# A change to a kernel

A Trainium2 kernel in raw Bass. Each change is traced through the code before it is run; then its result is given, and at the end why.

## The inputs

From the reference program:

~~~python
D_MODEL = 2048
BATCH = 1
SEQ = 256
DEPTH = 1
DEC_BATCH = 8
DEC_SEQ = 1
PAST_LEN = 2048
PAGE_SIZE = 128
A_HEADS = 12
A_HD = 64
A_W = A_HEADS * A_HD
BRANCHES = ((128, 1), (512, 4), (2048, 16))
MAX_WIN = max(w for w, _ in BRANCHES)
A_SCALE = A_HD ** -0.5
NUM_BUCKETS = 32
MAX_DISTANCE = MAX_WIN
POOL_WINDOWS = (2, 4, 8, 16)
POOL_G = len(POOL_WINDOWS)
POOL_W = D_MODEL - A_W
POOL_C = POOL_W // POOL_G
POOL_HIST = max(POOL_WINDOWS) - 1
IN_W = 3 * A_W + POOL_W
N_MEM = 256
X_HEADS = 4
X_HD = 128
X_W = X_HEADS * X_HD
X_SCALE = X_HD ** -0.5
N_GROUPS = 4
E_PER_GROUP = 8
N_EXPERTS = N_GROUPS * E_PER_GROUP
TOP_K = 2
D_EXPERT = 512
MOE_BLOCK = 128
EPS = 1e-6
kernel_name = "hymba_dilated_pool_hmoe_step"
~~~

The reference program's inputs, by name, type and shape:

~~~text
x_prompt: float32 [1, 256, 2048]
x_sample: float32 [8, 1, 2048]
cache_win_k: float32 [1, 8, 2048, 12, 64]
cache_win_v: float32 [1, 8, 2048, 12, 64]
state_pool: float32 [1, 8, 15, 1280]
cache_mem_k: float32 [1, 8, 256, 4, 128]
cache_mem_v: float32 [1, 8, 256, 4, 128]
mem_prompt: float32 [1, 256, 2048]
rel_bias: float32 [32, 12]
norm_mix_g: float32 [1, 2048]
w_in: float32 [1, 2048, 3584]
q_norm_g: float32 [1, 64]
k_norm_g: float32 [1, 64]
pool_w: float32 [1, 4, 320, 320]
pool_scale: float32 [1, 1280]
w_out: float32 [1, 2048, 2048]
norm_cross_g: float32 [1, 2048]
norm_mem_g: float32 [1, 2048]
w_cq: float32 [1, 2048, 512]
w_ck: float32 [1, 2048, 512]
w_cv: float32 [1, 2048, 512]
cq_norm_g: float32 [1, 128]
ck_norm_g: float32 [1, 128]
w_co: float32 [1, 512, 2048]
norm_ffn_g: float32 [1, 2048]
w_rg: float32 [1, 2048, 4]
b_rg: float32 [1, 4]
w_re: float32 [1, 2048, 32]
b_re: float32 [1, 32]
w_e_gate: float32 [1, 32, 2048, 512]
w_e_up: float32 [1, 32, 2048, 512]
w_e_down: float32 [1, 32, 512, 2048]
~~~

## The kernel

This version passes the check below. Parts that the changes do not touch are left out, as marked.

~~~python
from contextlib import ExitStack
import math
import numpy as np
import concourse.bass as bass
from concourse import mybir
F32 = mybir.dt.float32
I32 = mybir.dt.int32
U32 = mybir.dt.uint32
ALU = mybir.AluOpType
ACT = mybir.ActivationFunctionType
AX = mybir.AxisListType
P = 128
D = 2048
KT = D // P
SEQ = 256
PT = SEQ // P
NB = 8
TOK = SEQ + NB
TC = SEQ + 32
# ... lines 20 to 27 left out
WB = 2048
NM = 256
XH, XD = 4, 128
XW = XH * XD
NG, EG = 4, 8
NE = NG * EG
# ... lines 34 to 36 left out
BLK = 32
# ... lines 38 to 40 left out
BRANCHES = ((128, 1), (512, 4), (2048, 16))
# ... lines 42 to 47 left out
def bias_columns(dist):
    dist = np.asarray(dist)
    out = np.zeros((NBUCKET + 1, len(dist)), np.float32)
    for c, d in enumerate(dist):
        mult = sum(1 for w, s in BRANCHES if 0 <= d <= w and d % s == 0)
# ... lines 53 to 58 left out
DEC_ROWS = (P, 97, 96)
DEC_OFF = (0, P, P + 97)
NDEC = sum(DEC_ROWS)
# ... lines 62 to 107 left out
def hybrid_decoder_layer(nc, a):
    with ExitStack() as ctx:
# ... lines 110 to 114 left out
        xs_dram = nc.dram_tensor("moe_in", (NBLK * BLK, D), F32, kind="Internal").ap()
        ys_dram = nc.dram_tensor("moe_out", (NBLK * BLK, D), F32, kind="Internal").ap()
        ring = sb("ring", [P, 3, 8192])
        x3 = sb("x3", [P, 3, D])
        hT = sb("hT", [P, KT, TC])
# ... lines 120 to 126 left out
        psm = sb("psm", [P, 2, NDEC])
# ... lines 128 to 134 left out
        st = sb("st", [P, 152])
# ... lines 136 to 140 left out
        hmT = slot2[:, 0:KT * NM].rearrange("p (k t) -> p k t", k=KT)
# ... lines 142 to 145 left out
        qkt_flat = qkT[:].rearrange("p a h t -> p (a h t)")
        rb = psm[:, 0, 0:H]
        rbs = psm[:, 0, 16:144].rearrange("p (i h) -> p i h", i=4)
# ... lines 149 to 154 left out
        zf = z[:].rearrange("p t n -> p (t n)")
        CK, CV, IN0 = 0, 1, 2
        POOLW = IN0 + NCH
        WOUT = POOLW + 1
        CQ, CO = WOUT + 4, WOUT + 5
# ... lines 160 to 175 left out
        memr = zf[:, 0:2 * D].rearrange("p (t n) -> p t n", t=2)
# ... lines 177 to 179 left out
        xq = zf[:, 0:3 * XW].rearrange("p (t n) -> p t n", t=3)
        xqT = zf[:, 1536:1536 + XH * SEQ].rearrange("p (h t) -> p h t", h=XH)
        xsq = zf[:, 2560:2560 + XW]
        oT = slot2[:, 0:XH * TC].rearrange("p (h t) -> p h t", h=XH)
        xprb = slot2[:, 1152:2176].rearrange("p (b j) -> p b j", b=2)
        xprT = slot2[:, 2176:3200].rearrange("p (b j) -> p b j", b=2)
        xkv = [zf[:, lo:lo + 2 * XW].rearrange("p (t n) -> p t n", t=2) for lo in (3072, 4096, 5120, 7168, 8192)]
# ... lines 187 to 189 left out
        xn = zf[:, 0:3 * D].rearrange("p (t n) -> p t n", t=3)
        M0 = 3 * D
        ffn_dump = zf[:, M0 + 900:M0 + 900 + D]
# ... lines 193 to 203 left out
        const_landed, x_landed = sem("const_landed"), sem("x_landed")
        w_landed = [sem("w_landed0"), sem("w_landed1")]
        v_filled, v_freed = sem("v_filled"), sem("v_freed")
        a_filled, a_freed = sem("a_filled"), sem("a_freed")
        dve_seq = sem("dve_seq")
        squared, mean_ready, root_ready, diag_ready = sem("squared"), sem("mean_ready"), sem("root_ready"), sem("diag_ready")
        zeros_ready, pads_ready = sem("zeros_ready"), sem("pads_ready")
# ... lines 211 to 213 left out
        keys_stored, rows_stored, stored = sem("keys_stored"), sem("rows_stored"), sem("stored")
# ... lines 215 to 220 left out
        keys_used, vals_used = sem("keys_used"), sem("vals_used")
# ... lines 222 to 225 left out
        xn_ready, exp_in, exp_out = sem("xn_ready"), sem("exp_in"), sem("exp_out")
# ... lines 227 to 243 left out
        def piece_landed(eng, i):
            n = i // 2 + 1
            if i % 2 == POOLW % 2 and i >= POOLW:
                n += POOL_DMAS - 1
            eng.wait_ge(w_landed[i % 2], 16 * n)
# ... lines 249 to 257 left out
        V_PRE = V_MK + 1 + 12
        QUERIES = {4: (0, 1, 2), 5: (3, 4, 5), 6: (6, 7)}
        V_QUERY = {4: 2 * 2, 5: 2 * 5, 6: 2 * 8}
# ... lines 261 to 267 stand in the diff
                eng.wait_ge(v_filled, V_MK + i)
            elif i < POOLW:
                n = i - IN0
                eng.wait_ge(v_filled, V_PRE + n + 1 + (FLIPS if n > 1 else 0) + V_QUERY.get(n, 0))
            elif i == POOLW:
                eng.wait_ge(a_filled, A_DEC - 1)
            elif i < CQ:
                eng.wait_ge(v_filled, V_WOUT - 12 + 3 * (i - WOUT + 1))
            else:
                eng.wait_ge(v_filled, {CQ: V_CQ, CO: V_CO}[i])
# ... lines 278 to 281 left out
        def xkv_ready(eng, j):
            eng.wait_ge(xkv_landed[j % XKVB], 16 * (j // XKVB + 1))
# ... lines 284 to 287 left out
        def _(sp):
            def big(i):
                if i >= 2:
                    piece_used(sp, i - 2)
                done = w_landed[i % 2]
                if IN0 <= i < POOLW:
                    n = i - IN0
                    src = a["w_in"][0][:, 512 * n:512 * n + 512].rearrange("(p k) n -> p k n", k=KT)
                elif i == POOLW:
                    g2 = a["pool_w"][0]
                    for c in range(2):
                        sp.dma_start(pw[:, 0:8, :].rearrange("p (g c) d -> p g c d", c=2)[:, :, c],
                                     g2[:, c * P:c * P + P, :].rearrange("g p d -> p g d")).then_inc(done, 16)
                    for o in range(2):
                        sp.dma_start(pw[64 * o:64 * o + 64, 8:10, :],
                                     g2[o:PG:2, 2 * P:PC, :].rearrange("g p d -> p g d")).then_inc(done, 16)
                    return
                elif WOUT <= i < CQ:
                    n = i - WOUT
                    src = a["w_out"][0][:, 512 * n:512 * n + 512].rearrange("(k p) n -> p k n", p=P)
                elif i < CO:
                    w = {CK: "w_ck", CV: "w_cv", CQ: "w_cq"}[i]
                    src = a[w][0].rearrange("(p k) n -> p k n", k=KT)
                else:
                    src = a["w_co"][0].rearrange("(k p) n -> p k n", p=P)
                    sp.dma_start(ring[:, i % 2, :].rearrange("p (k n) -> p k n", k=XH), src).then_inc(done, 16)
# ... lines 314 to 322 stand in the diff
                             (poolsc[:].rearrange("p a g b -> p (a g b)"), cc("pools")), (sel[:], cc("sel"))):
# ... lines 324 to 330 stand in the diff
                sp.dma_start(gqk[:, i, :], a[g].to_broadcast([P, HD])).then_inc(const_landed, 16)
            for i, g in enumerate(("cq_norm_g", "ck_norm_g")):
# ... lines 333 to 338 stand in the diff
            sp.wait_ge(brow_stored, 16)
            sp.dma_start(hankel.rearrange("p (h j) -> p h j", h=H),
                         bass.AP(tensor=bias_dram.tensor, offset=0, ap=[[1, P], [384, H], [1, SEQ]]))\
                .then_inc(bias_landed, 16)
            big(IN0)
# ... lines 344 to 346 left out
            for i in range(IN0 + 1, IN0 + 6):
                big(i)
            sp.wait_ge(qk_normed, 3)
            for dst, src in ((a["win_k_prompt"][0, 0].rearrange("(t p) h e -> p t (h e)", p=P), z[:, 0:2, AW:2 * AW]),
                             (a["win_k_sample"][0, :, WB - 1].rearrange("b h e -> b (h e)"), z[0:NB, 2, AW:2 * AW])):
                sp.dma_start(dst, src).then_inc(keys_stored, 16)
            for i in range(IN0 + 6, POOLW + 1):
                big(i)
            piece_used(sp, POOLW - 2)
            sp.dma_start(state[0:NB * HIST, :], a["state_pool"][0].rearrange("b s n -> (b s) n")).then_inc(state_landed, 16)
            sp.wait_ge(a_freed, A_MEM + 2 * NCH)
            sp.wait_ge(v_freed, V_IN)
            for dst, src in ((a["win_v_prompt"][0, 0].rearrange("(t p) h e -> p t (h e)", p=P), z[:, 0:2, 2 * AW:3 * AW]),
                             (a["win_v_sample"][0, :, WB - 1].rearrange("b h e -> b (h e)"), z[0:NB, 2, 2 * AW:3 * AW]),
                             (a["pool_prompt"][0, 0], z[P - HIST:P, 1, 3 * AW:IN_W]),
                             (a["pool_sample"][0, :, HIST - 1], z[0:NB, 2, 3 * AW:IN_W])):
                sp.dma_start(dst, src).then_inc(rows_stored, 16)
# ... lines 364 to 369 stand in the diff
                    sp.wait_ge(mem_stored, 2 * 16)
                    sp.dma_start(mv, a["mem_v_prompt"][0, 0].rearrange("(t p) h e -> p t (h e)", p=P)).then_inc(mv_landed, 16)
                    for w, lo, n in (("w_rg", 0, NG), ("w_re", NG, NE)):
                        sp.dma_start(wr[:, :, lo:lo + n], a[w][0].rearrange("(p k) n -> p k n", k=KT)).then_inc(router_landed, 16)
                    for w, lo, n in (("b_rg", 0, NG), ("b_re", NG, NE)):
                        sp.dma_start(b36[lo:lo + n, :], a[w][0].rearrange("(n o) -> n o", o=1)).then_inc(router_landed, 16)
            def expert_weights(i, e):
                first = isinstance(i, int)
                for half in range(2):
                    if first:
# ... lines 380 to 400 left out
            for t in range(3):
                sp.wait_ge(x_final, t + 1)
                if t < 2:
                    sp.dma_start(a["y_prompt"][0, t * P:(t + 1) * P, :], x3[:, t, :]).then_inc(stored, 16)
                else:
                    sp.dma_start(a["y_sample"][:, 0], x3[0:NB, 2, :]).then_inc(stored, 16)
            sp.wait_ge(stored, 3 * 16)
            sp.wait_ge(copied, (2 * NB + 1) * 16)
            sp.wait_ge(keys_stored, 2 * 16)
            sp.wait_ge(rows_stored, 4 * 16)
            sp.wait_ge(mem_stored, 2 * 16)
        @block.gpsimd
        def _(pool):
            pool.wait_ge(zeros_ready, 2)
            piece_used(pool, CK)
            pool.dma_start(xs_dram.rearrange("(p r) n -> p (r n)", p=P).rearrange("p (r n) -> p r n", n=512),
                           zero_row.unsqueeze(1).to_broadcast([P, NBLK * BLK // P * D // 512, 512])).then_inc(xs_zeroed, 16)
            def cache_copy(i):
                b, kv = i // 2, i % 2
                src = a[("cache_win_k", "cache_win_v")[kv]][0, b, 1:WB].rearrange("s h e -> (s h e)")
                dst = a[("win_k_sample", "win_v_sample")[kv]][0, b, 0:WB - 1].rearrange("s h e -> (s h e)")
                pool.dma_start(dst.rearrange("(p f) -> p f", p=96), src.rearrange("(p f) -> p f", p=96)).then_inc(copied, 16)
# ... lines 423 to 441 left out
            pool.wait_ge(a_freed, A_MEM + 2 * NCH)
            for b in range(NB):
                if b == 2:
# ... lines 445 to 448 left out
                    pool.wait_ge(a_freed, A_ATT)
                if b >= 3:
                    pool.wait_ge(vals_used, b - 2)
                window_rows(1, b, vbuf[b % 3], val_landed[b % 3])
            pool.dma_start(a["pool_sample"][0, :, 0:HIST - 1], a["state_pool"][0, :, 1:HIST]).then_inc(copied, 16)
            pool.wait_ge(a_freed, A_DEC)
# ... lines 455 to 458 left out
            for j in range(2 * NB):
# ... lines 460 to 464 left out
                if j >= XKVB:
                    if j - XKVB < NB:
                        pool.wait_ge(keys_used, NB + j - XKVB + 1)
                    else:
                        pool.wait_ge(vals_used, j - XKVB + 1)
                c = a[("cache_mem_k", "cache_mem_v")[kv]][0, b].rearrange("(t p) h e -> p t (h e)", p=P)
                pool.dma_start(xkv[j % XKVB], c).then_inc(xkv_landed[j % XKVB], 16)
# ... lines 472 to 474 left out
            pool.wait_ge(xn_ready, 3)
            pool.wait_ge(slots_ready, 1)
            for s in range(2):
                for t in range(3):
                    n = P if t < 2 else NB
                    pool.indirect_dma_start(xs_dram[:, :], bass.IndirectOffsetOnAxis(ap=slot_i[0:n, s, t:t + 1], axis=0),
                                            xn[0:n, t, :], None).then_inc(scattered, 16)
            pool.wait_ge(scattered, 6 * 16)
            def block_rows(i):
                if not isinstance(i, int):
                    pool.wait_ge(xt_filled, i)
                rows = xs_dram[0:BLK] if isinstance(i, int) else xs_dram[bass.ds(i * BLK, BLK)]
                for c in range(4):
                    pool.dma_start(xe[32 * c:32 * c + 32, :], rows[:, 512 * c:512 * c + 512]).then_inc(xe_landed, 16)
# ... lines 489 to 510 left out
        def _(pe):
            nv = na = nd = 0
            mm = nc.tensor.matmul
            def vbank():
                nonlocal nv
                if nv >= 4:
                    pe.wait_ge(v_freed, nv - 3)
                nv += 1
                return VB[(nv - 1) % 4]
            def abank():
                nonlocal na
                if na >= 4:
                    pe.wait_ge(a_freed, na - 3)
                na += 1
                return AB[(na - 1) % 4]
# ... lines 526 to 536 stand in the diff
                        for k in range(4):
                            last = mm(bk[:, P * k:P * k + P], cols[:, 4 * j + k, :], dg[:, t, :], start=True, stop=True)
                        last.then_inc(v_filled, 1)
            def project(xT, w, nk, tile, bk, filled):
                for k in range(nk):
                    last = mm(bk[:, :], xT[:, k, tile * P:tile * P + P], w[:, k, :], start=(k == 0), stop=(k == nk - 1))
                last.then_inc(filled, 1)
            def project_sample(xT, w, nk, bk, filled):
                for k in range(nk):
                    for c in range(4):
                        last = mm(bk[32 * c:32 * c + 32, 0:P], xT[:, k, SEQ:TC], w[:, k, P * c:P * c + P],
                                  start=(k == 0), stop=(k == nk - 1))
                last.then_inc(filled, 1)
            pe.wait_ge(const_landed, 16 * N_CONST)
            pe.wait_ge(zeros_ready, 2)
            bk = vbank()
            mm(bk[0:H, 0:384], rb[0:33], ohp[0:33, :], start=True, stop=True).then_inc(v_filled, 1)
# ... lines 554 to 566 stand in the diff
                for j in range(2):
                    for t in range(2):
                        last = nc.tensor.transpose(bk[:, P * (2 * j + t):P * (2 * j + t) + P],
# ... lines 570 to 572 left out
            def query_row(rows, lo, n, b):
                bk = vbank()
                mm(bk[:, 0:n], ident[0:NB, b:b + 1].to_broadcast([NB, P]), rows[0:NB, 2, lo:lo + n], start=True, stop=True)\
                    .then_inc(v_filled, 1)
            for n in range(NCH):
# ... lines 578 to 593 left out
                if n == 1:
                    pe.wait_ge(bias_landed, 16)
                    for f in range(FLIPS):
                        mm(vbank()[:, :], flip, hankel[:, 512 * f:512 * f + 512], start=True, stop=True)\
                            .then_inc(v_filled, 1)
            def turn_scores(tiles, offs, base):
                pe.wait_ge(keys_used, NB * (base + 1))
                for hf in range(2):
# ... lines 602 to 604 left out
                    last.then_inc(v_filled, 1)
            def turn_probs(tiles, offs, base):
                for hf in range(2):
                    pe.wait_ge(s_probs, 2 * base + hf + 1)
                    bk = abank()
                    for t, n in enumerate(tiles):
# ... lines 611 to 619 left out
                            last = nc.tensor.transpose(bk[:, P * (2 * j + t):P * (2 * j + t) + P],
                                                       z[:, t, s * AW + P * (pair + j):s * AW + P * (pair + j) + P], ident[:])
                    last.then_inc(a_filled, 1)
# ... lines 623 to 631 stand in the diff
                        turn(s - 1)
                    if s >= 2:
                        value(s - 2)
            probs_seen = 0
            turned = {}
            def score_win(h):
                r = slice(64 * (h % 2), 64 * (h % 2) + 64)
                bk = vbank()
                mm(bk[:, 0:P], qkT[r, 0, h // 2, 0:P], qkT[r, 1, h // 2, 0:P], start=True, stop=True)
                mm(bk[:, P:3 * P], qkT[r, 0, h // 2, P:SEQ], qkT[r, 1, h // 2, :], start=True, stop=True)\
                    .then_inc(v_filled, 1)
# ... lines 643 to 648 left out
            def value_win(h):
                pe.wait_ge(a_freed, turned[h])
# ... lines 651 to 685 left out
            def values_of(b, tiles, widths, buf, banks):
# ... lines 687 to 691 left out
                if i < 3:
                    last.then_inc(vals_used, 1)
                else:
                    last.then_inc(v_filled, len(banks))
            def own_heads(masked_rows, ktiles):
                pe.wait_ge(v_freed, nv)
                bk = abank()
                for k in range(ktiles):
                    last = mm(bk[:, 4 * k:4 * k + 4], masked_rows[:, P * k:P * k + P], sel[:], start=True, stop=True)
                    if k == 0:
                        last.then_inc(vals_used, 1)
# ... lines 703 to 709 left out
            pe.wait_ge(a_freed, A_ATT + 2)
            for b in range(NB):
# ... lines 712 to 718 left out
                if b == 3:
                    pe.wait_ge(a_freed, na)
# ... lines 721 to 726 left out
            all_emptied()
            for i in range(WOUT, WOUT + 4):
                piece_landed(pe, i)
# ... lines 730 to 736 stand in the diff
            project_sample(hT, wk(CQ), KT, abank(), a_filled)
            project(hT, wk(CQ), KT, 1, vbank(), v_filled)
            pe.wait_ge(xq_normed, 3)
            for pair in range(2):
                bk = abank()
                for j in range(2):
                    for t in range(2):
                        last = nc.tensor.transpose(bk[:, P * (2 * j + t):P * (2 * j + t) + P],
                                                   xq[:, t, P * (2 * pair + j):P * (2 * pair + j) + P], ident[:])
                last.then_inc(a_filled, 1)
            all_emptied()
            def score_mem(h):
                bk = vbank()
                for t in range(2):
                    last = mm(bk[:, NM * t:NM * t + NM], xqT[:, h, P * t:P * t + P], mkT[:, h, :], start=True, stop=True)
                last.then_inc(v_filled, 1)
            def turn_mem(h):
                bk = abank()
                for m in range(2):
                    for t in range(2):
                        last = nc.tensor.transpose(bk[:, SEQ * m + P * t:SEQ * m + P * t + P],
                                                   xprb[:, h % 2, NM * t + P * m:NM * t + P * m + P], ident[:])
                last.then_inc(a_filled, 1)
                turned[h] = na
            def value_mem(h):
                if h == 0:
                    pe.wait_ge(mv_landed, 16)
                pe.wait_ge(a_freed, turned[h])
                bk = abank()
                for m in range(2):
                    last = mm(bk[:, 0:SEQ], mv[:, m, XD * h:XD * h + XD], xprT[:, h % 2, SEQ * m:SEQ * m + SEQ],
# ... lines 768 to 776 stand in the diff
                if b % 4 == 0:
                    banks = [vbank()]
                xkv_ready(pe, NB + b)
                values_of(b, (P, P), ((0, XW),), xkv[(NB + b) % XKVB], banks)
# ... lines 781 to 794 stand in the diff
            for k in range(KT):
                last = mm(bk[0:36, 0:TOK], wr[:, k, :], hT[:, k, 0:TOK], start=(k == 0), stop=(k == KT - 1))
            last.then_inc(v_filled, 1)
            pe.wait_ge(v_freed, nv)
            bk = vbank()
# ... lines 800 to 802 left out
            last.then_inc(v_filled, 1)
            pe.wait_ge(pairs_ready, 1)
            bk = vbank()
            pairs, before = rt[:, 0:96], rt[:, 96:224]
            mm(bk[:, 0:128], ones, before, start=True, stop=False)
            mm(bk[:, 0:96], tri[:], pairs, start=False, stop=True).then_inc(v_filled, 1)
            pe.wait_ge(over_cols_ready, 1)
            bk = vbank()
            mm(bk[:, 0:NE], ones[0:NE, :], rt[0:NE, 224:256], start=True, stop=True).then_inc(v_filled, 1)
            all_emptied()
            def expert(i):
                first = isinstance(i, int)
# ... lines 815 to 854 left out
        def _(act):
            na = nroot = nsq = 0
            def filled():
                nonlocal na
                na += 1
                act.wait_ge(a_filled, na)
                return AB[(na - 1) % 4]
            def freed(ins):
                ins.then_inc(a_freed, 1)
            def norm_squares(rows, tiles, dump, col):
                nonlocal nroot, nsq
                for t in range(tiles):
                    if t:
                        act.wait_ge(squared, nsq)
                    nsq += 1
                    nc.scalar.activation(dump, rows[:, t, :], ACT.Square, accum_out=st[:, col + t:col + t + 1])\
                        .then_inc(squared, 1)
                roots(st[:, col + 3:col + 3 + tiles], st[:, col + 6:col + 6 + tiles])
            def roots(src, dst):
                nonlocal nroot
                nroot += 1
                act.wait_ge(mean_ready, nroot)
                nc.scalar.activation(dst, src, ACT.Sqrt).then_inc(root_ready, 1)
            def head_squares(rows, t, n, width, dump, heads):
                nonlocal nsq
                nsq += 1
                nc.scalar.activation(dump[0:n, 0:width], rows[0:n, t, 0:width], ACT.Square).then_inc(squared, 1)
# ... lines 882 to 888 left out
            act.wait_ge(x_landed, 32)
            act.wait_ge(squared, nsq)
            norm_squares(x3, 3, norm_dump, 0)
            freed(nc.scalar.copy(mk[:, 0, :], filled()[:, :]))
            act.wait_ge(a_freed, na)
            act.wait_ge(v_freed, V_MK)
# ... lines 895 to 901 left out
            for n in range(NCH):
                if n == 3:
                    act.wait_ge(a_freed, na)
                    act.wait_ge(v_freed, V_PRE + 3 + FLIPS)
# ... lines 906 to 916 left out
            def sample_exps(base, width):
                for hf in range(2):
                    act.wait_ge(s_biased, 2 * base + hf + 1)
                    nc.scalar.activation(psm[:, hf, 0:width], psm[:, hf, 0:width], ACT.Exp, bias=st[:, 112 + hf:113 + hf],
                                         accum_out=st[:, 114 + hf:115 + hf]).then_inc(s_exped, 1)
            sample_exps(0, NDEC)
            heads_done = 0
            def attend(nh, parts, probs, turn, value):
                nonlocal heads_done
                for s in range(nh + 2):
                    if s < nh:
# ... lines 928 to 930 left out
                        for j, (lo, hi) in enumerate(parts):
                            last = nc.scalar.activation(probs[:, s % 2, lo:hi], probs[:, s % 2, lo:hi], ACT.Exp,
                                                        bias=st[:, 96 + q + j:97 + q + j],
                                                        accum_out=st[:, 104 + q + j:105 + q + j])
# ... lines 935 to 948 left out
            def probs_back(tiles):
                for hf in range(2):
                    bk = filled()
                    for t, n in enumerate(tiles):
                        last = nc.scalar.copy(s_in[0:n, t, hf, :], bk[0:n, P * t:P * t + P])
                    freed(last)
            def sample_out(dst, kts, hf):
                bk = filled()
                freed(nc.scalar.copy(dst[:, 0:kts, SEQ + 4 * hf:SEQ + 4 * hf + 4],
# ... lines 958 to 961 left out
            for kt in range(10):
                pool_map(kt)
# ... lines 964 to 972 stand in the diff
            act.wait_ge(v_freed, V_CQ)
            for t in range(3):
                if t:
                    act.wait_ge(xq_normed, t)
                head_squares(xq, t, P if t < 2 else NB, XW, xsq, XH)
            act.wait_ge(xq_normed, 3)
            for pair in range(2):
# ... lines 980 to 991 stand in the diff
            nc.scalar.activation(rt[:, 1312:1315], rt[:, 1312:1315], ACT.Exp).then_inc(exp_out, 1)
            def expert(i):
                first = isinstance(i, int)
# ... lines 995 to 999 left out
                if not first:
# ... lines 1001 to 1003 left out
                rows = ys_dram[0:BLK] if first else ys_dram[bass.ds(i * BLK, BLK)]
                for c in range(4):
                    act.dma_start(rows[:, 512 * c:512 * c + 512], yo[32 * c:32 * c + 32, :]).then_inc(y_stored, 16)
# ... lines 1007 to 1014 left out
        def _(dve):
            nv = nseq = nroot = nsq = 0
            V = nc.vector
            def filled():
                nonlocal nv
                nv += 1
                dve.wait_ge(v_filled, nv)
                return VB[(nv - 1) % 4]
            def link(ins):
                nonlocal nseq
                nseq += 1
                ins.then_inc(dve_seq, 1)
                dve.wait_ge(dve_seq, nseq)
            def mean_root(sums, mean, root, inv, n):
                nonlocal nroot
                V.tensor_scalar(mean, sums, 1.0 / n, EPS, ALU.mult, ALU.add).then_inc(mean_ready, 1)
# ... lines 1031 to 1046 stand in the diff
                        V.tensor_tensor(dst[:, 4 * j:4 * j + 4, P * t:P * t + n], src,
                                        gT[:, gain, 4 * j:4 * j + 4].unsqueeze(2).to_broadcast([P, 4, n]), ALU.mult)\
                            .then_inc(v_freed, 1)
            def head_norm(rows, t, n, heads, width, squares, gain, done):
                nonlocal nsq
                nsq += 1
                dve.wait_ge(squared, nsq)
                sm, mean, root, inv = (st[0:n, c:c + heads] for c in (128, 32, 64, 128))
                link(V.tensor_reduce(sm, squares[0:n, 0:heads * width].rearrange("p (h e) -> p h e", h=heads), AX.X, ALU.add))
                mean_root(sm, mean, root, inv, width)
                r3 = rows[0:n, t, 0:heads * width].rearrange("p (h e) -> p h e", h=heads)
                link(V.tensor_tensor(r3, r3, inv.unsqueeze(2).to_broadcast([n, heads, width]), ALU.mult))
                gs = [gain[0:n, g, :].unsqueeze(1) for g in (range(2) if heads == 2 * H else done[1])]
# ... lines 1060 to 1064 left out
            def sample_scores(buf, b, tiles, widths, heads_of, width):
                hf, i = b // 4, b % 4
                rows = buf[b % len(buf)]
                for (lo, n) in widths:
                    src = rows[:, :, lo:lo + n]
                    V.tensor_tensor(src, src, filled()[:, 0:n].unsqueeze(1).to_broadcast([P, tiles, n]), ALU.mult)\
                        .then_inc(v_freed, 1)
                dve.wait_ge(v_freed, nv)
                V.tensor_reduce(s_in[:, 0:tiles, hf, 32 * i:32 * i + heads_of],
                                rows.rearrange("p t (h e) -> p t h e", e=width), AX.X, ALU.add).then_inc(keys_used, 1)
            def sample_softmax(base, width, scale, rows):
                for hf in range(2):
                    bk = filled()
                    if rows is not None:
                        V.scalar_tensor_tensor(out=psm[:, hf, 0:width], in0=bk[:, 0:width], scalar=scale, in1=rows,
                                               op0=ALU.mult, op1=ALU.add).then_inc(v_freed, 1)
                    else:
                        V.tensor_scalar(psm[:, hf, 0:width], bk[:, 0:width], scale, None, ALU.mult).then_inc(v_freed, 1)
# ... lines 1083 to 1088 stand in the diff
                    V.tensor_scalar(psm[:, hf, 0:width], psm[:, hf, 0:width], st[:, 122 + hf:123 + hf], None, ALU.mult)\
                        .then_inc(s_probs, 1)
            V.memset(rbs[0:32].rearrange("p i h -> p (i h)"), 0.0)
            V.memset(x3[:, 2, :], 0.0).then_inc(zeros_ready, 1)
            V.memset(s_in[:].rearrange("p a b c -> p (a b c)"), 0.0)
            V.memset(rb[32:33], 1.0)
            link(V.memset(rbs[32:33].rearrange("p i h -> p (i h)"), 1.0))
            dve.nop().then_inc(zeros_ready, 1)
# ... lines 1097 to 1105 stand in the diff
            for t in range(2):
                head_norm(mk, t, P, XH, XD, msq, gxx, (mk_normed, (1,)))
            V.tensor_copy(mv[:, 1, :], filled()[:, :]).then_inc(v_freed, 1)
# ... lines 1109 to 1115 stand in the diff
            V.memset(kbuf[1][96:P, 1:3], 0.0).then_inc(pads_ready, 1)
            for i in range(NCH):
                queries = iter(QUERIES.get(i, ()))
                def next_scores():
                    for b in queries:
                        key_ready(dve, b)
                        sample_scores(kbuf, b, 3, ((0, 512), (512, 256)), H, HD)
# ... lines 1123 to 1127 left out
                V.tensor_copy(z[:, 1, 512 * i:512 * i + 512], filled()[:, :]).then_inc(v_freed, 1)
                next_scores()
                for n in range(FLIPS if i == 1 else 0):
                    V.tensor_copy(bias_flat[:, 512 * n:512 * n + 512], filled()[:, :]).then_inc(v_freed, 1)
                if i == 2:
                    dve.wait_ge(v_freed, nv)
                    dve.wait_ge(a_freed, A_MEM + 2 * 3)
                    for t in range(3):
                        head_norm(z, t, P if t < 2 else NB, 2 * H, HD, sq, gqk, (qk_normed, None))
            assert nv == V_IN
# ... lines 1138 to 1143 stand in the diff
                for s in range(nh + 1):
                    if s < nh:
                        bk = filled()
                        if s >= 2:
                            dve.wait_ge(a_freed, a_before + turn_job(s - 2) + 1)
                        enter(s, bk)
                        dve.wait_ge(v_freed, nv)
                        q = 4 * (s % 2)
                        for j, (lo, hi) in enumerate(parts):
                            last = V.tensor_reduce(st[:, 116 + j:117 + j], probs[:, s % 2, lo:hi], AX.X, ALU.max)
                        link(last)
                        V.tensor_scalar(st[:, 96 + q:98 + q], st[:, 116:118], -1.0, None, ALU.mult).then_inc(biased, 1)
# ... lines 1156 to 1167 left out
            def enter_win(h, bk):
                V.scalar_tensor_tensor(out=prb[:, h % 2, 0:P], in0=bk[:, 0:P], scalar=HD ** -0.5, in1=bias[:, h, P:SEQ],
                                       op0=ALU.mult, op1=ALU.add)
                V.scalar_tensor_tensor(out=prb[:, h % 2, P:3 * P], in0=bk[:, P:3 * P], scalar=HD ** -0.5, in1=bias[:, h, :],
                                       op0=ALU.mult, op1=ALU.add).then_inc(v_freed, 1)
            dve.wait_ge(keys_stored, 2 * 16)
            dve.wait_ge(a_freed, A_QKT)
            attend(H, ((0, P), (P, 3 * P)), prb, enter_win, A_QKT)
            def sample_mask(widths, out, m, a_before):
                for hf in range(2):
                    if hf:
                        dve.wait_ge(a_freed, a_before + 1)
                    for j, (lo, n) in enumerate(widths):
                        last = V.tensor_tensor(out[:, lo:lo + n], filled()[:, 0:n], m[:, lo:lo + n], ALU.mult)
# ... lines 1182 to 1203 stand in the diff
            for t in range(3):
                head_norm(xq, t, P if t < 2 else NB, XH, XD, xsq, gxx, (xq_normed, (0,)))
# ... lines 1206 to 1227 stand in the diff
            L36 = R(260, 36)
            pen, le, eq, c1, oh1, oh2 = R(370, 4), R(384, NE), R(480, NE), R(576, NE), R(672, NE), R(768, NE)
            lg2, ohg, m1, m2, cm = R(1300, 4), R(864, 4), R(880, 1), R(884, 1), R(888, 1)
# ... lines 1231 to 1233 left out
            base = moec[:, NE:2 * NE].unsqueeze(1).to_broadcast([P, 3, NE])
# ... lines 1235 to 1242 left out
            dve.nop().then_inc(v_freed, 1)
# ... lines 1244 to 1275 left out
            TT(before[:, 3 * NE:4 * NE], before[:, 2 * NE:3 * NE], pairs[:, 2, :], ALU.add).then_inc(pairs_ready, 1)
# ... lines 1277 to 1289 left out
            V.tensor_scalar(rt[0:NE, 224:256], tri[0:NE, 0:NE], cm[0:NE, 0, :], None, ALU.mult).then_inc(over_cols_ready, 1)
# ... lines 1291 to 1310 left out
            dve.nop().then_inc(v_freed, 2)
            dve.nop().then_inc(slots_ready, 1)
            def expert(i):
                first = isinstance(i, int)
# ... lines 1315 to 1317 left out
                V.tensor_tensor(XT.rearrange("p j (c s) -> p j c s", c=4), pb[0][:, :].rearrange("p (j c s) -> p j c s", j=4, c=4),
                                gT[:, 3, :].rearrange("p (c j) -> p j c", j=4).unsqueeze(3).to_broadcast([P, 4, 4, 32]),
                                ALU.mult).then_inc(xt_ready, 1)
                dve.wait_ge(gate_exp, i + 1)
                V.tensor_scalar(gd, ge, 1.0, None, ALU.add).then_inc(hid_seq, 1)
# ... lines 1323 to 1325 left out
                V.tensor_tensor(gd, pb[1][:, 0:P], gr, ALU.mult).then_inc(hid_seq, 1)
                dve.wait_ge(hid_seq, 3 * i + 3)
                V.tensor_tensor(hid, pb[1][:, P:2 * P], gd, ALU.mult).then_inc(hid_ready, 1)
# ... lines 1329 to 1369 left out
~~~

## The check

Each version is built for the chip and then run in the instruction-level simulator with its race detector on. The run must end, and the outputs must be finite and agree with the reference within bounds. A version can fail by a data race, a semaphore race, a deadlock, NaN or inf, wrong values, a read of memory that it has not written, or a refusal by the build. The simulator fills memory that was never written with NaN and refuses most reads of bytes that still belong to an earlier tile. The race detector takes semaphore waits and drains, with what follows from them, as order. Queue order serves between TensorE's matmuls and transposes, except in the row-tile case below; on another engine it does not order a compute instruction's write after an earlier compute instruction's read, whatever the distance. It also counts as data races, when nothing orders them, two engines on one PSUM bank and 32-partition quadrant, reads included; two matmuls from different row tiles of one tiling mode into one bank and quadrant; and two Pool instructions in which different Q7 cores both read or both write the same 16 partitions, the cores being counted from each operand's start partition. A wait on an engine's compute instruction covers its earlier compute instructions. Most reads of SBUF or PSUM bytes last written under another tensor's name are refused, padding included.

## Change 1, to the kernel above

~~~diff
--- before.py
+++ after.py
@@ -261,7 +261,9 @@
         V_IN = V_PRE + NCH + FLIPS + 2 * NB
         V_WOUT = V_IN + 2 + H + 4 + 12
         V_CQ = V_WOUT + 12 + 1
-        V_CO = V_CQ + XH + NB + 2 + 2 + 12
+        V_XP = V_CQ + XH
+        V_XR = V_XP + 8 + NB + 2 + 8
+        V_CO = V_XR + 2 + 4
         N_CONST = 22
         def piece_used(eng, i):
             if i < IN0:
@@ -314,9 +316,6 @@
                     return
                 sp.dma_start(wk(i), src).then_inc(done, 16)
             sp.dma_start(memr, a["mem_prompt"][0].rearrange("(t p) n -> p t n", p=P)).then_inc(mem_landed, 16)
-            sp.dma_start(x3[:, 0:2, :], a["x_prompt"][0].rearrange("(t p) n -> p t n", p=P)).then_inc(x_landed, 16)
-            sp.wait_ge(zeros_ready, 1)
-            sp.dma_start(x3[0:NB, 2, :], a["x_sample"][:, 0]).then_inc(x_landed, 16)
             for dst, src in ((ident[:], cc("ident")), (rb[0:NBUCKET], a["rel_bias"]),
                              (ohp[0:33], cc("ohp", 33)), (ohs[0:33], cc("ohs", 33)),
                              (tri[:], cc("tri")), (flip, cc("flip")), (moec[:], cc("moe")),
@@ -324,7 +323,6 @@
                 sp.dma_start(dst, src).then_inc(const_landed, 16)
             for i in range(4):
                 sp.dma_start(rbs[0:NBUCKET, i, 0:H], a["rel_bias"]).then_inc(const_landed, 16)
-            big(0)
             for i, g in enumerate(("norm_mix_g", "norm_mem_g", "norm_cross_g", "norm_ffn_g")):
                 sp.dma_start(gT[:, i, :], a[g][0].rearrange("(p k) -> p k", k=KT)).then_inc(const_landed, 16)
             for i, g in enumerate(("q_norm_g", "k_norm_g")):
@@ -333,6 +331,7 @@
                 sp.dma_start(gxx[:, i, :], a[g].to_broadcast([P, XD])).then_inc(const_landed, 16)
             with nc.allow_non_contiguous_dma(reason="1280 scale values, one per partition"):
                 sp.dma_start(psc[:], a["pool_scale"][0].rearrange("(k p) -> p k", p=P)).then_inc(const_landed, 16)
+            big(0)
             big(1)
             sp.wait_ge(v_freed, 2)
             sp.dma_start(bias_dram[:, :], brow[0:H, :]).then_inc(brow_stored, 16)
@@ -364,6 +363,7 @@
             sp.wait_ge(keys_stored, 2 * 16)
             sp.wait_ge(a_freed, A_QKT)
             sp.dma_start(poolc, cc("pool")).then_inc(poolc_landed, 16)
+            sp.wait_ge(rows_stored, 4 * 16)
             for i in range(WOUT, CO + 1):
                 big(i)
                 if i == WOUT + 2:
@@ -526,11 +526,11 @@
             def all_emptied():
                 pe.wait_ge(v_freed, nv)
                 pe.wait_ge(a_freed, na)
-            def norm_turn(rows, tiles):
+            def norm_turn(rows, first, end):
                 nonlocal nd
                 nd += 1
                 pe.wait_ge(diag_ready, nd)
-                for t in range(tiles):
+                for t in range(first, end):
                     cols = rows[:, t, :].rearrange("p (m k) -> p k m", k=KT)
                     for j in range(4):
                         bk = vbank()
@@ -554,13 +554,13 @@
             bk = vbank()
             mm(bk[:, 0:NDEC], rbs[0:33].rearrange("p i h -> p (i h)"), ohs[0:33, :], start=True, stop=True)\
                 .then_inc(v_filled, 1)
-            norm_turn(memr, 2)
+            norm_turn(memr, 0, 2)
             all_emptied()
             for i in (CK, CV):
                 piece_landed(pe, i)
                 project(hmT, wk(i), KT, 0, abank(), a_filled)
                 project(hmT, wk(i), KT, 1, vbank(), v_filled)
-            norm_turn(x3, 3)
+            norm_turn(x3, 0, 3)
             pe.wait_ge(mk_normed, 2)
             for pair in range(2):
                 bk = abank()
@@ -623,9 +623,10 @@
             all_emptied()
             def attend(nh, score, turn, value):
                 nonlocal probs_seen
+                score(0)
                 for s in range(nh + 2):
-                    if s < nh:
-                        score(s)
+                    if s + 1 < nh:
+                        score(s + 1)
                     if 1 <= s <= nh:
                         probs_seen += 1
                         pe.wait_ge(probs_ready, probs_seen)
@@ -730,7 +731,7 @@
                 project(mixT, wk(i), KT, 0, vbank(), v_filled)
                 project(mixT, wk(i), KT, 1, vbank(), v_filled)
                 project_sample(mixT, wk(i), KT, vbank(), v_filled)
-            norm_turn(x3, 3)
+            norm_turn(x3, 0, 3)
             all_emptied()
             piece_landed(pe, CQ)
             project(hT, wk(CQ), KT, 0, abank(), a_filled)
@@ -768,9 +769,15 @@
                               start=(m == 0), stop=(m == 1))
                 last.then_inc(a_filled, 1)
             attend(XH, score_mem, turn_mem, value_mem)
-            for b in range(NB):
-                query_row(xq, 0, XW, b)
+            pe.wait_ge(a_freed, na)
+            piece_landed(pe, CO)
+            wo = ring[:, CO % 2, :].rearrange("p (k n) -> p k n", k=XH)
+            for n in range(4):
+                for t in range(2):
+                    project(oT, wo[:, :, 512 * n:512 * n + 512], XH, t, vbank(), v_filled)
+                    query_row(xq, 0, XW, 2 * n + t)
             turn_scores((P, P), (0, P), 1)
+            norm_turn(x3, 0, 2)
             turn_probs((P, P), (0, P), 1)
             pe.wait_ge(a_freed, na)
             for b in range(NB):
@@ -781,14 +788,9 @@
                 if b % 4 == 3:
                     own_heads(xmasked, XH)
             all_emptied()
-            piece_landed(pe, CO)
-            wo = ring[:, CO % 2, :].rearrange("p (k n) -> p k n", k=XH)
             for n in range(4):
-                w = wo[:, :, 512 * n:512 * n + 512]
-                project(oT, w, XH, 0, vbank(), v_filled)
-                project(oT, w, XH, 1, vbank(), v_filled)
-                project_sample(oT, w, XH, vbank(), v_filled)
-            norm_turn(x3, 3)
+                project_sample(oT, wo[:, :, 512 * n:512 * n + 512], XH, vbank(), v_filled)
+            norm_turn(x3, 2, 3)
             all_emptied()
             pe.wait_ge(router_landed, 4 * 16)
             bk = vbank()
@@ -964,9 +966,17 @@
                 if kt == 1:
                     sample_out(mixT, H // 2, 0)
             sample_out(mixT, H // 2, 1)
-            act.wait_ge(v_freed, V_WOUT)
-            norm_squares(x3, 3, zf[:, 0:D], 0)
-            act.wait_ge(squared, nsq)
+            def chunk_squares(n, tiles):
+                nonlocal nsq
+                act.wait_ge(squared, nsq)
+                for t in tiles:
+                    nsq += 1
+                    nc.scalar.activation(qkt_flat[:, 512 * t:512 * t + 512], x3[:, t, 512 * n:512 * n + 512], ACT.Square,
+                                         accum_out=st[:, 12 + 4 * t + n:13 + 4 * t + n]).then_inc(squared, 1)
+            for n in range(4):
+                act.wait_ge(v_freed, V_WOUT - 12 + 3 * (n + 1))
+                chunk_squares(n, range(3))
+            roots(st[:, 3:6], st[:, 6:9])
             freed(nc.scalar.copy(xq[:, 0, :], filled()[:, :]))
             sample_rows(xq, filled(), 0)
             act.wait_ge(a_freed, na)
@@ -980,12 +990,18 @@
                 freed(nc.scalar.copy(xqT[:, 2 * pair:2 * pair + 2, :].rearrange("p j t -> p (j t)"), filled()[:, :]))
             attend(XH, ((0, NM), (NM, 2 * NM)), xprb, lambda h: freed(nc.scalar.copy(xprT[:, h % 2, :], filled()[:, :])),
                    lambda h: freed(nc.scalar.copy(oT[:, h, 0:SEQ], filled()[:, 0:SEQ])))
+            for n in range(4):
+                act.wait_ge(v_freed, V_XP + 4 * n + 3)
+                chunk_squares(n, range(2))
             sample_exps(1, NM)
+            roots(st[:, 3:5], st[:, 6:8])
             probs_back((P, P))
             for hf in range(2):
                 sample_out(oT, XH, hf)
-            act.wait_ge(v_freed, V_CO)
-            norm_squares(x3, 3, ffn_dump, 0)
+            for n in range(4):
+                act.wait_ge(v_freed, V_XR + 2 + n + 1)
+                chunk_squares(n, range(2, 3))
+            roots(st[:, 5:6], st[:, 8:9])
             act.wait_ge(exp_in, 1)
             nc.scalar.activation(rt[:, 1300:1312], rt[:, 1300:1312], ACT.Exp).then_inc(exp_out, 1)
             act.wait_ge(exp_in, 2)
@@ -1031,16 +1047,19 @@
                 nroot += 1
                 dve.wait_ge(root_ready, nroot)
                 link(V.reciprocal(inv, root))
-            def norm_scales(tiles, col=0):
+            def norm_scales(first, end, col=0, chunks=1):
                 nonlocal nsq
-                nsq += tiles
+                nsq += (end - first) * chunks
                 dve.wait_ge(squared, nsq)
-                mean_root(*(st[:, col + c:col + c + tiles] for c in (0, 3, 6, 9)), D)
-                for t in range(tiles):
+                if chunks > 1:
+                    link(V.tensor_reduce(st[:, first:end], st[:, 12 + 4 * first:12 + 4 * end].rearrange("p (t n) -> p t n", n=4),
+                                         AX.X, ALU.add))
+                mean_root(*(st[:, col + c + first:col + c + end] for c in (0, 3, 6, 9)), D)
+                for t in range(first, end):
                     last = V.tensor_scalar(dg[:, t, :], ident[:], st[:, col + 9 + t:col + 10 + t], None, ALU.mult)
                 last.then_inc(diag_ready, 1)
-            def norm_rows(tiles, gain, dst):
-                for t in range(tiles):
+            def norm_rows(first, end, gain, dst):
+                for t in range(first, end):
                     for j in range(4):
                         n = P if t < 2 else 32
                         src = filled()[:, :].rearrange("p (k m) -> p k m", k=4)[:, :, 0:n]
@@ -1083,6 +1102,7 @@
                     dve.wait_ge(v_freed, nv)
                     link(V.tensor_reduce(st[:, 120:121], psm[:, hf, 0:width], AX.X, ALU.max))
                     V.tensor_scalar(st[:, 112 + hf:113 + hf], st[:, 120:121], -1.0, None, ALU.mult).then_inc(s_biased, 1)
+            def sample_probs(base, width):
                 for hf in range(2):
                     dve.wait_ge(s_exped, 2 * base + hf + 1)
                     link(V.reciprocal(st[:, 122 + hf:123 + hf], st[:, 114 + hf:115 + hf]))
@@ -1097,9 +1117,9 @@
             dve.wait_ge(const_landed, 16 * N_CONST)
             V.tensor_copy(brow[0:H, :], filled()[0:H, 0:384]).then_inc(v_freed, 1)
             V.tensor_copy(biasS, filled()[:, 0:NDEC]).then_inc(v_freed, 1)
-            norm_scales(2, 12)
-            norm_rows(2, 1, hmT)
-            norm_scales(3)
+            norm_scales(0, 2, 12)
+            norm_rows(0, 2, 1, hmT)
+            norm_scales(0, 3)
             V.tensor_copy(mk[:, 1, :], filled()[:, :]).then_inc(v_freed, 1)
             assert nv == V_MK
             dve.wait_ge(v_freed, nv)
@@ -1109,7 +1129,7 @@
             dve.wait_ge(v_freed, nv)
             dve.wait_ge(a_freed, 2)
             dve.nop().then_inc(mk_normed, 1)
-            norm_rows(3, 0, hT)
+            norm_rows(0, 3, 0, hT)
             assert nv == V_PRE
             piece_used(dve, CV)
             V.memset(kbuf[0][96:P, 1:3], 0.0)
@@ -1138,6 +1158,7 @@
             dve.wait_ge(keys_used, NB)
             V.memset(mixT[:, :, TOK:TC], 0.0)
             sample_softmax(0, NDEC, HD ** -0.5, biasS)
+            sample_probs(0, NDEC)
             heads_done = 0
             def attend(nh, parts, probs, enter, a_before):
                 nonlocal heads_done
@@ -1182,22 +1203,24 @@
                         last.then_inc(v_freed, 1)
             dve.wait_ge(mask_landed, 16)
             sample_mask(((0, 512), (512, 256)), masked, mask, A_SEL - 1)
-            def add_rows(n, p_rows):
+            def add_prompt(n, t):
                 c = slice(512 * n, 512 * n + 512)
-                for t in range(2):
-                    V.tensor_tensor(x3[:, t, c], filled()[:, :], x3[:, t, c], ALU.add).then_inc(v_freed, 1)
+                V.tensor_tensor(x3[:, t, c], filled()[:, :], x3[:, t, c], ALU.add).then_inc(v_freed, 1)
+            def add_sample(n):
                 bk = filled()
                 for j in range(4):
                     d = x3[0:NB, 2, 512 * n + P * j:512 * n + P * j + P]
                     last = V.tensor_tensor(d, bk[32 * j:32 * j + NB, 0:P], d, ALU.add)
                 last.then_inc(v_freed, 1)
             for n in range(4):
-                add_rows(n, None)
+                add_prompt(n, 0)
+                add_prompt(n, 1)
+                add_sample(n)
             dve.wait_ge(v_freed, nv)
             assert nv == V_WOUT
             V.memset(oT[:, :, TOK:TC], 0.0)
-            norm_scales(3)
-            norm_rows(3, 2, hT)
+            norm_scales(0, 3, chunks=4)
+            norm_rows(0, 3, 2, hT)
             V.tensor_copy(xq[:, 1, :], filled()[:, :]).then_inc(v_freed, 1)
             assert nv == V_CQ
             dve.wait_ge(v_freed, nv)
@@ -1206,22 +1229,32 @@
             attend(XH, ((0, NM), (NM, 2 * NM)), xprb,
                    lambda h, bk: V.tensor_scalar(xprb[:, h % 2, :], bk[:, :], XD ** -0.5, None, ALU.mult).then_inc(v_freed, 1),
                    A_XQT)
-            for b in range(NB):
-                xkv_ready(dve, b)
-                sample_scores(xkv, b, 2, ((0, XW),), XH, XD)
+            for n in range(4):
+                for t in range(2):
+                    add_prompt(n, t)
+                    xkv_ready(dve, 2 * n + t)
+                    sample_scores(xkv, 2 * n + t, 2, ((0, XW),), XH, XD)
             sample_softmax(1, NM, XD ** -0.5, None)
+            norm_scales(0, 2, chunks=4)
+            sample_probs(1, NM)
+            norm_rows(0, 2, 3, hT)
+            assert nv == V_XR
             dve.wait_ge(mask_landed, 32)
             sample_mask(((0, XW),), xmasked, xmask, A_XQT + 2 * XH + 2)
+            def expert_rows(t):
+                V.tensor_scalar(xn[:, t, :].rearrange("p (k m) -> p k m", k=KT), x3[:, t, :].rearrange("p (m k) -> p k m", k=KT),
+                                st[:, 9 + t:10 + t], None, ALU.mult).then_inc(xn_ready, 1)
+            dve.wait_ge(vals_used, 2 * NB)
+            expert_rows(0)
+            expert_rows(1)
             for n in range(4):
-                add_rows(n, None)
+                add_sample(n)
             dve.wait_ge(v_freed, nv)
             assert nv == V_CO
-            norm_scales(3)
-            norm_rows(3, 3, hT)
+            norm_scales(2, 3, chunks=4)
+            norm_rows(2, 3, 3, hT)
             V.memset(ones, 1.0)
-            for t in range(3):
-                V.tensor_scalar(xn[:, t, :].rearrange("p (k m) -> p k m", k=KT), x3[:, t, :].rearrange("p (m k) -> p k m", k=KT),
-                                st[:, 9 + t:10 + t], None, ALU.mult).then_inc(xn_ready, 1)
+            expert_rows(2)
             dve.wait_ge(router_landed, 4 * 16)
             V.tensor_scalar(LT, filled()[0:36, 0:TOK], b36, None, ALU.add).then_inc(v_freed, 1)
             R = lambda lo, n: rt[:, lo:lo + 3 * n].rearrange("p (t n) -> p t n", t=3)
~~~

### Trace

1. Hunks, in order.
- Constants: V_XP, V_XR and a new V_CO.
- Sync queue: the `memr` load stays. Two loads into `x3` with `.then_inc(x_landed, 16)` go, and so does `sp.wait_ge(zeros_ready, 1)` between them.
- Sync queue: `big(0)` moves behind the gain and scale loads. `sp.wait_ge(rows_stored, 4 * 16)` is added before the WOUT pieces.
- PE: `norm_turn(rows, first, end)`. `attend` scores one head ahead. The prompt rows of the CO projection are interleaved with the query rows, then `norm_turn(x3, 0, 2)`. Sample rows come last, with `norm_turn(x3, 2, 3)`.
- ACT: `chunk_squares` dumps into `qkt_flat`, with sums in st columns 12 to 23. `roots` is called separately.
- DVE: `norm_scales` and `norm_rows` take ranges, with a chunk reduce. `sample_probs` is split off. `add_prompt`, `add_sample` and early `expert_rows` are added.

2. V counts. V_XP = V_CQ + 4 (mem scores). Eight projections, eight query rows, two turned scores and eight `norm_turn` banks give 26, so V_XR = V_CQ + 30. Two value banks and four sample banks give V_CO = V_CQ + 36. The old total was 28, with 12 projection banks and no FFN norm banks; the extra eight are the early norm banks. The asserts agree with this.

3. Order of V banks in the mixed loop. PE per n: project t=0, query 2n, project t=1, query 2n+1. DVE per n: `add_prompt(n, 0)`, scores 2n, `add_prompt(n, 1)`, scores 2n+1. For n=0 the second add frees count V_XP+3, for n=3 V_XP+15. ACT waits for `V_XP + 4 * n + 3`, so both x3 chunks are written before it squares them.

4. Is the one-ahead scoring in `attend` a cycle? PE at s=0 issues score(1), at s=1 score(2) and then turn(0), at the last trips no score. DVE's `enter` for s=2 waits for turn(0)'s copy, and turn(0) needs only probs_ready 1, which DVE supplies without entering s=2. A-bank order is unchanged. V banks recycle behind `pe.wait_ge(v_freed, nv - 3)`. No cycle arises. In the window case odd and even heads use different row tiles, but successive heads take successive banks.

5. Squares and roots. ACT issues 4*3 = 12 chunk squares, three head squares, then 8, then 4. DVE adds 12, three single ones, 8 and 4 to its own `nsq`, in the same order. The sums land in st[12+4t+n]; tile 2 takes 20 to 23, which is the slice `12 + 4 * first:12 + 4 * end` for first=2. Roots (3:6 to 6:9), (3:5 to 6:8) and (5:6 to 8:9) match `mean_root`'s slices. Each new chunk begins with `act.wait_ge(squared, nsq)`, so the dump rewrite is ordered.

6. Between softmax and probabilities: DVE raises s_biased twice, then waits for squares that ACT issued before `sample_exps`. It raises mean_ready, and ACT reaches `roots` after the exps. PE's `norm_turn(x3, 0, 2)` needs banks that `norm_rows(0, 2, 3, hT)` frees; DVE gets there because `sample_probs` needs only s_exped. Five `norm_turn` calls meet five `norm_scales` calls.

7. Early `expert_rows`. Tiles 0 and 1 cover zf[0:4096], over xq, xqT, xsq and xkv[0]. Does the last value buffer (j=15, slot 0) still have a reader? `dve.wait_ge(vals_used, 2 * NB)` is met by the first matmul of the last `own_heads`, and PE matmuls complete in program order, so values_of(7) has read it. The remaining matmuls of that `own_heads` still read `xmasked`, whose address is in left-out lines; nothing is concluded from it. The `qkt_flat` tenants are likewise left out.

8. CO projection: `pe.wait_ge(a_freed, na)` precedes it, so ACT's copies into oT[:, :, 0:SEQ] are in place. The sample columns are read only by `project_sample`, after `all_emptied()`. ring slot 1 is held until v_filled reaches V_CO, the last sample projection. This place holds.

9. Now the removed loads. Before the change, the two printed increments were `x3[:, 0:2, :]` from x_prompt and `x3[0:NB, 2, :]` from x_sample, 16 each, 32 in all. ACT still has `act.wait_ge(x_landed, 32)` ahead of `norm_squares(x3, 3, norm_dump, 0)`. Are the loads reissued elsewhere? No added line in the diff names x_landed, x_prompt or x_sample. The hunk offsets chain without a gap (314 to 316, 324 to 323, 333 to 331, 364 to 363, 526 to 526, and onward to 1031 to 1047), so no hunk that changes the number of lines is missing. Could a left-out, unchanged line also load them? Then the old version would have had two unordered writers of x3 and 64 increments against a wait for 32, which the passing check speaks against.

10. Following it: x_landed stays at 0. The Trainium skill's DMA page says a completed DMA raises its semaphore by 16 once its data has landed; with no DMA there is no raise. ACT stops at the wait, before `freed(nc.scalar.copy(mk[:, 0, :], ...))`. DVE passes the memory norm, then in `norm_scales(0, 3)` waits for squares that ACT never issues. PE fills the CK and CV banks and stops in `norm_turn(x3, 0, 3)` at diag_ready. The sync queue's later pieces wait on PE's fills. All these queues stand still.

11. Does another failure come first? x3 tiles 0 and 1 would be unwritten memory, but their first reader is ACT's square, behind the blocked wait, so no NaN and no refused read is met. The moved `big(0)` only delays piece 0, and const_landed still gets its transfers. The added rows_stored wait follows the DMAs that raise it.

12. Weighing: the reordering, counts and norm splits hold on the printed lines, with two addresses unseen. The lost x loads are certain on every schedule and are met early, before any of the new phases. The forecast is a hang at `act.wait_ge(x_landed, 32)`.

Verdict before the run: it deadlocks (chance of passing: 4 in 100).

### Result

The version failed with a data race.

~~~text
RaceCondition: Single-core race (core 0)
WRITE(psm) without proper synchronization with prior op WRITE(psm) which is DVE instruction #1, but this WRITE is only synchronized with DVE instructions through #0. The current op is SDMA packets on HWDGE queue of SP (qSPDynamicHW) engines 0,1,2,3,4,5,6,7,8,9,10,11,12,13,14,15 (#10 on engine 0).
Prior Instruction I-3541 : DVE Memset out=[dt.float32@psm_set+16:[[642, 32], [1, 128]]] mode=Const constant=0 
Current Instruction I-62 :  SP DMACopy out=[dt.float32@psm_set+16:[[642, 32], [1, 12]]] in=[dt.float32@in_rel_bias_dram_set:[[12, 32], [1, 12]]] queue=qSPDynamicHW mode=Copy oob_is_err=True cce_op=AluOpType.bypass single_packet=False ant_dge_precooked=True  update:S[const_landed]+=16
~~~

## Trying a fix

The message says that the SP DMA of `in_rel_bias` into `psm` at element 16, 32 partitions by 12, is not ordered after DVE instruction #1, the memset of the same rows over 128 columns; SP is synchronized with DVE only through #0. These are `rbs[0:NBUCKET, i, 0:H]` and `V.memset(rbs[0:32]...)`. The next memset, of `x3[:, 2, :]`, raises `zeros_ready` and follows the `rbs` one, so the deleted `sp.wait_ge(zeros_ready, 1)` ordered both. A repair can put that wait ahead of the four `rbs` loads. The same deletion took both `x3` loads, the only printed raises of `x_landed`, while ACT still waits for 32. They return with the wait; the `x_sample` load needs the zeroed tile first.

~~~diff
--- before.py
+++ after.py
@@ -317,4 +317,7 @@
                 sp.dma_start(wk(i), src).then_inc(done, 16)
             sp.dma_start(memr, a["mem_prompt"][0].rearrange("(t p) n -> p t n", p=P)).then_inc(mem_landed, 16)
+            sp.dma_start(x3[:, 0:2, :], a["x_prompt"][0].rearrange("(t p) n -> p t n", p=P)).then_inc(x_landed, 16)
+            sp.wait_ge(zeros_ready, 1)
+            sp.dma_start(x3[0:NB, 2, :], a["x_sample"][:, 0]).then_inc(x_landed, 16)
             for dst, src in ((ident[:], cc("ident")), (rb[0:NBUCKET], a["rel_bias"]),
                              (ohp[0:33], cc("ohp", 33)), (ohs[0:33], cc("ohs", 33)),
~~~

The wait covers DVE's `x3` memset and the `rbs` memset before it, so the four bias loads and the sample load follow both. Two loads raise `x_landed` to 32, which lets ACT pass. No new cycle: DVE raises `zeros_ready` before it waits on `const_landed`. The risk lies in the phases never reached so far: the squares dumped in `qkt_flat` and the early `expert_rows` may meet tenants placed on left-out lines. The printed counts agree, so a pass is likelier than not. Chance of passing: 68 in 100.

The patched version passed the check.

The pass shows the race gone. It confirms too that, with both loads back, nothing waits forever on `x_landed`; the hang itself was never run, and the patched version was not run on a chip. The patch cures both faults. It gives up the deletion of the `x3` loads ahead of the constants. The loads in the constants loop wait as well, as before the change; on the printed lines the wait could also stand directly before the `rbs` loop, with the sample load behind it.

## Why change 1 failed

By the check, only semaphore waits and drains, with what follows from them, order an SP DMA after a DVE write, and a wait on an engine's compute instruction covers its earlier compute instructions. Before the change that rule protected the `rbs` rows through an increment on another tile's memset.

The second fault has its own rule: a wait for at least 32 passes only when increments worth 32 exist. The two deleted loads supplied them.

A chip is exposed too. The Trainium skill's architecture page says engines run in parallel, ordered only by semaphores, and calls unsynced access to one memory a real hazard. A late memset would zero loaded bias values. As the memset opens the DVE block, it would likely finish first (not run).

The trace in hindsight. Step 1 recorded that `sp.wait_ge(zeros_ready, 1)` goes, yet no later step asked what it ordered. Step 9 followed only the two loads, and step 11, asking whether another failure comes first, looked at unwritten `x3`, `big(0)` and `const_landed`. It never took up the removed wait.

The printed code showed what was needed: `rbs` is a view of `psm`, DVE's first two memsets write `rbs[0:32]` and `x3[:, 2, :]`, and SP's `rbs` loads came after the wait. Listing the writers of each later DMA destination would have found the pair. Step 11's finding that no other failure comes first was therefore false, and so was step 12's forecast that the run would end in a hang.

The second fault is sound on the printed lines: nothing raises `x_landed`, while ACT does `act.wait_ge(x_landed, 32)`. No run shows that hang. The other counts (V_XR = V_CQ + 30, V_CO = V_CQ + 36) recount correctly.

To carry over. When a change moves or deletes DMAs together with a semaphore wait among them, list every later DMA on that queue whose destination another engine also reads or writes, or whose source another engine writes, and check which wait still orders each pair. One wait may have covered several earlier memsets.
